# A change to a kernel

A Trainium2 kernel in raw Bass. Each change is traced through the code before it is run; then its result is given, and at the end why.

## The inputs

From the reference program:

~~~python
D_MODEL = 1024
BATCH = 1
SEQ = 256
DEPTH = 2
GRID_W = 64
CTX_LEN = 256
N_HEADS = 16
HEAD_DIM = D_MODEL // N_HEADS
NA_ROWS = 8
NA_COLS = 16
CONV_WIDTH = 3
FFN_HIDDEN = -(-8 * D_MODEL // (3 * 256)) * 256
EPS = 1e-6
NEG_INF = -1e30
DEPTH_2 = 1
N_ATTN_HEADS = 8
ATTN_HEAD_DIM = 64
KV_LATENT = 256
N_IDX_HEADS = 8
IDX_HEAD_DIM = 32
TOPK_MAX = 256
Q_BLOCK = 128
N_RWKV_HEADS = 8
RWKV_HEAD_DIM = 64
DECAY_LORA = 64
AAA_LORA = 64
GATE_LORA = 160
N_GROUPS = 4
EXPERTS_PER_GROUP = 8
N_EXPERTS = N_GROUPS * EXPERTS_PER_GROUP
D_EXPERT = 512
TOP_K_EXPERTS = 2
NORM_EPS = 1e-6
GN_EPS = 64e-5
ATTN_W = N_ATTN_HEADS * ATTN_HEAD_DIM
RWKV_W = N_RWKV_HEADS * RWKV_HEAD_DIM
IDX_Q_W = N_IDX_HEADS * IDX_HEAD_DIM
SHIFT_W = 3 * RWKV_W + DECAY_LORA + AAA_LORA + GATE_LORA
IN_SPLITS = (ATTN_W, KV_LATENT, IDX_Q_W, IDX_HEAD_DIM, N_IDX_HEADS, SHIFT_W, D_MODEL, D_MODEL)
IN_W = ATTN_W + KV_LATENT + IDX_Q_W + IDX_HEAD_DIM + N_IDX_HEADS + SHIFT_W + 2 * D_MODEL
def setup_inputs(seed=0):
    out = dict(first_inputs(seed))
    for name, value in second_inputs(seed + 1).items():
        if name != "x":
            out[name + "_2"] = value
    return out
def setup_inputs(seed=0):
    import zlib
    import numpy as np
    out = dict(_drawn_inputs(seed))
    spreads = {}
    factors = {'attn_q_norm': 8.0,
     'attn_k_norm': 8.0,
     'attn_rpb': 60.301,
     'mix_norm_g_2': 4.759,
     'kv_norm_g_2': 64.0,
     'q_norm_g_2': 64.0,
     'k_norm_g_2': 64.0,
     'rwkv_w2_2': 52.704,
     'rwkv_a0_2': 8.0,
     'rwkv_a2_2': 3.239,
     'rwkv_k_k_2': 64.0,
     'rwkv_k_a_2': 8.0,
     'rwkv_r_k_2': 2.752,
     'rwkv_ln_w_2': 64.0,
     'rwkv_ln_b_2': 64.0,
     'moe_norm_g_2': 22.905,
     'router_expert_bias_2': 64.0,
     'rwkv_w0_2': 8.0}
    for name, (base, spread) in spreads.items():
        noise = np.random.default_rng([zlib.crc32(name.encode()), seed]).standard_normal(out[name].shape)
        drawn = base * np.exp(spread * noise) if base else spread * noise
        out[name] = __import__('jax').numpy.asarray(drawn.astype(out[name].dtype))
    for name, factor in factors.items():
        out[name] = (out[name] * factor).astype(out[name].dtype)
    return out
~~~

## The kernel

This version passes the check below. Parts that the changes do not touch are left out, as marked.

~~~python
from contextlib import ExitStack
import numpy as np
import concourse.bass as bass
from concourse import mybir
F32 = mybir.dt.float32
ALU = mybir.AluOpType
ACT = mybir.ActivationFunctionType
AX = mybir.AxisListType
P = 128
D = 1024
KD = D // P
SEQ = 256
# ... lines 13 to 23 left out
NE = 32
EPG = 8
CAP = 32
EG = P // CAP
NGR = NE // EG
# ... lines 29 to 56 left out
GU_LANDED, DN_LANDED, END_LANDED = (4, 1, 2, 3), (5, 8, 9), 10
# ... lines 58 to 73 left out
    before, total = {}, 0
# ... lines 75 to 79 left out
def plan_stream():
    plan, owners, count, shared = {}, [], [0] * 11, {}
    for name, n, size, ring, _ in STREAM:
        first = []
        d = LANDED.get(name, 0)
        o0 = OFFSET.get(name, 0)
        for s in range(min(n, ring)):
            a, b = o0 + s * size, o0 + (s + 1) * size
            hit = [o for o in owners if o[0] < b and a < o[1]] + [shared[k] for k in (s + d,) if k in shared]
            first.append(max(hit, key=lambda o: o[2])[3:] if hit else None)
        plan[name] = dict(n=n, size=size, ring=ring, first=first, base=list(count))
        for s in range(min(n, ring)):
            last = max(i for i in range(n) if i % ring == s)
            a, b = o0 + s * size, o0 + (s + 1) * size
            owners = [o for o in owners if not (a <= o[0] and o[1] <= b)]
            owners.append((a, b, len(plan) * 1000 + last, name, last))
            shared[s + d] = owners[-1]
            count[s + d] += 16 * (last // ring + 1)
        if name == "fin0":
            owners.append((FOLD_H, FOLD_W + 4096, len(plan) * 1000 + n - 1, name, n - 1))
        if name == "fout0":
            owners.append((FOLD_T, RING - 2048, len(plan) * 1000 + n - 1, name, n - 1))
        if name == "fin1":
            owners.append((16384, 20480, len(plan) * 1000 + n - 1, name, n - 1))
        if name == "qkv":
            owners.append((0, 16384, len(plan) * 1000 + n - 1, name, n - 1))
        if name == "wout":
            owners.append((GATE_STORE, RING, len(plan) * 1000, name, 0))
    plan["end"] = list(count)
    return plan
# ... lines 110 to 127 left out
def build(nc, xin, ada, cond, vecs, consts, colmask, dist, reset, rpb, rank_c, W, out):
    plan = plan_stream()
    MMB = count_products()
    with ExitStack() as ctx:
# ... lines 132 to 134 left out
        def sem(name):
            if name not in sems:
                sems[name] = ctx.enter_context(nc.semaphore(name))
            return sems[name]
        ring = sb("ring", RING)
        X = sb("X", 4096)
        A = sb("A", 20480)
        C = sb("C", NCONST)
        V = sb("V", NVEC)
        MOD = sb("MOD", 3 * 96)
        AB = sb("AB", 6 * 16)
        CS = sb("CS", 24)
        RN = sb("RN", 512)
        CM = sb("CM", 64)[:, :]
        SC = sb("SC", 1152 + 3 * D)
        CR = SC[:, 1152:1152 + 3 * D]
        SC3 = sb("SC3", 60)
        TAB = sb("TAB", 4)
        PS = ctx.enter_context(nc.psum_tensor("PS", [P, 8, 512], F32))
        def con(name, a=0, b=None):
            w = dict(CONSTS)[name]
            return C[:, COFF[name] + a:COFF[name] + (w if b is None else b)]
        def vec(name, a=0, b=None):
            w = dict(VECS)[name]
            return V[:, VOFF[name] + a:VOFF[name] + (w if b is None else b)]
        ident, ones, bo64 = con("ident"), con("ones"), con("bo64")
        eps, gn_eps, eps_q = (con("eps", i, i + 1) for i in range(3))
        def slot(stage, s, a, b, p0=0, p1=P):
            o = OFFSET.get(stage, 0) + plan[stage]["size"] * (s % plan[stage]["ring"])
            return ring[p0:p1, o + a:o + b]
        def slot_landed(eng, stage, s, turn=0):
            r = s % plan[stage]["ring"] + LANDED.get(stage, 0)
            eng.wait_ge(sem(f"landed{r}"), plan[stage]["base"][r] + 16 * (turn + s // plan[stage]["ring"] + 1))
        def gate_up_slot(k, a, b):
# ... lines 169 to 180 stand in the diff
            o = layer * 96 + chunk * 2 + cond
            return MOD[:, o:o + 1]
        def mod2(layer, c0):
            return MOD[:, layer * 96 + 2 * c0:layer * 96 + 2 * (c0 + 8)].rearrange("p (k c) -> p k c", c=2)
        NORMS = [(0, 0, 2, 0), (24, 0, 2, 0), (0, 1, 2, 0), (24, 1, 1, 0), (0, 2, 1, 1), (24, 2, 1, 1)]
        HB = [0]
        for nn in NORMS:
            HB.append(HB[-1] + 8 * nn[2])
        H = A[:, 0:4096]
        RES = [("cout", 16, 0, 2), ("fout0", 40, 0, 2), ("aout", 16, 1, 1), ("fout1", 40, 1, 1),
               ("wout", 16, 2, 1)]
        RB, _r = {}, 0
        for stage, _, _, s2 in RES:
            RB[stage] = _r
            _r += 8 * s2
        RB["end"] = _r
        def ahead(n):
            u = A[:, 8192:8192 + KD * AHEAD] if n == 1 else SC[:, 3200 - KD * AHEAD:3200]
            return u.rearrange("p (k t) -> p k t", t=AHEAD)
        def ahead_bias(n):
            return SC3[:, 40 + n:41 + n]
        def first_half(n, s):
            return 1 - s if n == 1 else s
        def h_of(k, T):
            return H[:, k * T:(k + 1) * T]
        def squares(n):
            return SC[:, 0:2048] if n == 5 else H
        def normed(n):
            return XE if n == 5 else H
# ... lines 210 to 253 left out
        BIAS1 = X[:, 2048:4096].rearrange("p (h t) -> p h t", h=HEADS2)
        BIAS0 = A[:, 14848:15872].rearrange("p (h t) -> p h t", h=HEADS2)
        RR, RK, RV = A[:, 2816:3840], A[:, 3840:4864], A[:, 4864:5888]
        DF = A[:, 16384:20224]
        WW, AA, GG, KK = A[:, 6912:7936], A[:, 7936:8960], A[:, 8960:9984], A[:, 9984:11008]
        TS, RNK, BB = A[:, 11008:12032], A[:, 12032:13056], A[:, 13056:14080]
        BON, LL, EE, RST = A[:, 14080:15104], A[:, 15104:16128], A[:, 16128:17152], A[:, 17152:18176]
        BT, KT, VT = TS, RNK, LL
        ABT, AKT, RBT, RKT = WW, AA, EE, RST
        TI, TIT = A[:, 18176:19200], A[:, 19200:20224]
        RKP, EN = TI, TIT
        PX, MXS = X[:, 2048:3072], [X[:, 3072:4096], SC[:, 0:1024]]
        YY = BB
        OR = SC[:, 2048:3072]
        RHS, SA, ST = SC[:, 0:256], SC[:, 256:512], SC[:, 512:1024]
        DC = SC[:, 1024:1040]
        HM = [SC[:, 128 + 256 * e:384 + 256 * e] for e in range(EG)]
        SGM, CWB = SC[:, 1152:2176], SC[:, 2176:3200]
        CTB = SC[0:NE, 3264:3520]
        PICK = SC[0:NE, 3520:4032].rearrange("p (e t) -> p e t", e=EG)
        XT = XE.rearrange("p (t d) -> p t d", t=2)
        YS, XG, HF = SC[:, 128:1152], SC[:, 1152:2176], SC[:, 2176:2688]
        PG = SC[:, 2688:2944].rearrange("p (t s) -> p t s", t=2)
        PTS = SC[:, 2944:3200]
        WPG = SC[:, 3264:3520].rearrange("p (t s) -> p t s", t=2)
        UPPER, IOTA = SC[:, 4032:4160], SC[:, 4160:4160 + CAP]
        RANK = SC[:, 0:64].rearrange("p (t e) -> p t e", t=2)
        IND = SC[:, 64:128].rearrange("p (t e) -> p t e", t=2)
        FLAG = ctx.enter_context(nc.sbuf_tensor("FLAG", [P, 1], mybir.dt.int32))
        LG = SC[:, 3264:3392].rearrange("p (t e) -> p t e", t=2)
# ... lines 284 to 289 stand in the diff
        H4 = H.rearrange("p (k s t) -> p k s t", k=KD, s=2)
        HID4 = HID[:, 0:KF * 512].rearrange("p (k s t) -> p k s t", k=KF, s=2)
        FT = [A[:, 0:2816].rearrange("p (k t) -> p k t", k=11),
              ring[:, FOLD_T:FOLD_T + 2816].rearrange("p (k t) -> p k t", k=11), HID4[:, 0:11, 0, :],
              ring[:, FOLD_T + 2816:FOLD_T + 5632].rearrange("p (k t) -> p k t", k=11)]
        FS = [ring[:, o:o + 1408].rearrange("p (k m) -> p k m", k=11) for o in FOLD_S]
        FHK = ring[:, 0:4096].rearrange("p (i k t) -> p i k t", i=4, k=4)
        FWK = [ring[:, 4096 + 2048 * b:6144 + 2048 * b].rearrange("p (i k m) -> p i k m", i=4, k=4) for b in range(2)]
        FWV = [ring[:, 8192 + 4096 * q:12288 + 4096 * q].rearrange("p (i k m) -> p i k m", i=4, k=4) for q in range(2)]
        H2 = A[:, 0:2048].rearrange("p (k s t) -> p k s t", k=KD, s=2)
        F1T = A[:, 2048:4096].rearrange("p (i k t) -> p i k t", i=4, k=4)
        F1W = [A[:, 9728:13824].rearrange("p (i k m) -> p i k m", i=4, k=4),
               ring[:, 16384:20480].rearrange("p (i k m) -> p i k m", i=4, k=4)]
        F1H = [HID[:, 512 * j:512 * j + 512].rearrange("p (q t) -> p q t", q=4) for j in range(11)]
        F1G = ST3[:, 0:2, :].rearrange("p b (s g t) -> p (b s) g t", s=2, g=2)
        FOUT1_BANKS = (3, 4, 5, 2)
        F1_GROUPS = {1: 0, 3: 1, 6: 2, 8: 3}
        FOUT1_GROUPS = {m: m + 4 for m in range(KD)}
        FIRST_KV = X[:, 3072:3328]
        GATE, UP, FIRST = ST3[:, 0, :], ST3[:, 1, :], ST3[:, 2, 0:256]
        SG = ring[:, GATE_STORE:RING].rearrange("p (m t) -> p m t", m=KD)
        TM = SC[:, 0:512]
        MG = XE
        RT = SC[:, 3392:3776]
        CMB = SC[:, 3200:3264].rearrange("p (t e) -> p t e", t=2)
        HSQ = SC[:, 0:1024].rearrange("p (b t) -> p b t", b=2)
        MX8 = SC[:, 1040:1056].rearrange("p (b t) -> p b t", b=2)
        NX, NMN, SMN = SC3[:, 16:20], SC3[:, 20:24], SC3[:, 24:28]
        GAIN_Q = [TAB[:, 2:3], TAB[:, 3:4]]
# ... lines 319 to 379 left out
        def count_of(eng):
            eng.wait_ge(sem("counted"), 1)
            return eng.value_load(FLAG[0:1, 0:1], min_val=0, max_val=SEQ)
        block = ctx.enter_context(nc.Block())
        @block.sync
        def _(sp):
            def load(stage, n):
                pl = plan[stage]
                s = n % pl["ring"]
                size = W[stage].shape[2]
                o = OFFSET.get(stage, 0) + s * pl["size"]
                sp.dma_start(ring[:, o:o + size], W[stage][n]).then_inc(
                    sem(f"landed{s + LANDED.get(stage, 0)}"), 16)
            sp.wait_ge(sem("vecs_in"), 16)
            sp.wait_ge(sem("consts_in"), 16)
            sig = {name: k for name, _, _, _, k in STREAM}
            def consumed(name, i):
                if name == "qkv":
                    if i < 2:
                        sp.wait_ge(sem("hn_mm"), 4 * (i + 1))
                    else:
                        sp.wait_ge(sem("v_mm"), (3, 9, 15, 21)[i - 2])
                elif name == "kvup":
                    sp.wait_ge(sem("va_mm"), 2)
                elif name == "gsig":
                    sp.wait_ge(sem("sig_mm"), i + 1)
                else:
                    sp.wait_ge(sem("product"), MMB[name] + (sig[name] * (i + 1)))
            for name, n, size, rg, k in STREAM:
                if name == "wout":
                    consumed("gsig", 7)
                for i in range(min(n, rg)):
                    prev = plan[name]["first"][i]
                    if prev is not None:
                        consumed(*prev)
                    if name in ("qkv", "win") and i == 5:
                        groups = PG_BASE[2 if name == "qkv" else 3]
                        sp.wait_ge(sem("ada_step"), ada_steps(groups))
                    load(name, i)
                if name == "ada0":
                    sp.dma_start(V[:, V_LATER:NVEC], vecs[:, V_LATER:NVEC]).then_inc(sem("vecs_in"), 16)
                    sp.dma_start(C[:, C_LATER:NCONST], consts[:, C_LATER:NCONST]).then_inc(sem("consts_in"), 16)
# ... lines 422 to 424 left out
            def source(stack, trip, i, period):
                if isinstance(trip, int):
                    return W[stack][trip * period + i]
                return W[stack][bass.ds(trip * period + i, 1), :, :].rearrange("a p n -> p (a n)")
            def gate_up_load(trip, n, d):
                sp.dma_start(GU_BUF[d], source("gu", trip, 4 * n + d, 12)).then_inc(sem(f"landed{GU_LANDED[d]}"), 16)
            def down_load(trip, n, q):
                sp.dma_start(DN_BUF[(n + q) % 3], source("dn", trip, 4 * n + q, 12)).then_inc(
                    sem(f"landed{DN_LANDED[(n + q) % 3]}"), 16)
            def turn_loads(trip, n, first=False):
                if first:
                    for h in range(2):
                        sp.wait_ge(sem("gu_free"), h + 1)
                        sp.dma_start(GU_BUF[0][:, 4096 * h:4096 * h + 4096], W["gu"][4][:, 4096 * h:4096 * h + 4096]).then_inc(
                            sem(f"landed{GU_LANDED[0]}"), 16)
                else:
                    sp.wait_ge(sem("gu_free"), trip * 21 + (7 * n - 5))
                    gate_up_load(trip, n, 0)
                sp.wait_ge(sem("gu_free"), trip * 21 + (7 * n - 3))
                gate_up_load(trip, n, 1)
                sp.wait_ge(sem("dn_free"), trip * 9 + (3 * n - 2))
                down_load(trip, n - 1, 3)
                sp.wait_ge(sem("gu_free"), trip * 21 + (7 * n - 1))
                gate_up_load(trip, n, 2)
                sp.wait_ge(sem("gu_mm"), trip * 3 + n)
                gate_up_load(trip, n, 3)
                for q in range(2):
                    sp.wait_ge(sem("dn_free"), trip * 9 + (3 * n - 1 + q))
                    down_load(trip, n, q)
                sp.wait_ge(sem("dn_mm"), trip * 3 + (n + 1))
                down_load(trip, n, 2)
            sp.wait_ge(sem("o_rwkv"), 1)
            gate_up_load(0, 0, 0)
            for q in range(3):
                down_load(0, 0, q)
            consumed("branch", 3)
            gate_up_load(0, 0, 1)
            consumed("wout", 0)
            gate_up_load(0, 0, 2)
            consumed("wout", 1)
            gate_up_load(0, 0, 3)
            turn_loads(0, 1, first=True)
# ... lines 467 to 475 stand in the diff
                sp.wait_ge(sem("y_out"), 2 * c + 2)
                sp.dma_start(out[:, c * 512:(c + 1) * 512], X[:, c * 512:(c + 1) * 512]).then_inc(sem("stored"), 16)
            sp.wait_ge(sem("stored"), 64)
        @block.gpsimd
        def _(pool):
            def group_loads(n, parts=range(PARTS)):
                for q in parts:
                    if n:
                        before = ada_steps(n - 1)
                        pool.wait_ge(sem("ada_step"), before + (q + 1) * (ada_steps(n) - before) // PARTS)
                    pool.dma_start(ADA[q], ada[n * PARTS + q]).then_inc(sem(f"ada_in{q}"), 16)
            slot_landed(pool, "ada0", 3)
            pool.dma_start(CR[:, 0:2 * D], cond[:, 0:2 * D]).then_inc(sem("cond_in"), 16)
            group_loads(0)
            def fold_conv(i):
                w = slot("conv", i, 0, 2048).rearrange("p (k g m) -> p g k m", k=KD, g=2)
                a11, a12, a21, a22 = w[:, 0, 0:4], w[:, 0, 4:8], w[:, 1, 0:4], w[:, 1, 4:8]
                f = CFW[i % 2]
                n = 4 * (i - 1)
                slot_landed(pool, "conv", i)
                pool.wait_ge(sem("product"), MMB["ada0"] + 5 if i < 2 else MMB["conv"] + 3 * (i - 1))
                pool.tensor_tensor(f[0], a21, a22, ALU.add).then_inc(sem("cv_sums"), 1)
                pool.wait_ge(sem("cv_sums"), n + 1)
                pool.tensor_tensor(f[1], f[0], a11, ALU.subtract).then_inc(sem("cv_sums"), 1)
                pool.wait_ge(sem("cv_sums"), n + 2)
                pool.tensor_tensor(f[3], a12, f[1], ALU.subtract).then_inc(sem("cv_sums"), 1)
                pool.tensor_tensor(f[2], a11, a21, ALU.subtract).then_inc(sem("cv_sums"), 1)
            for i in range(1, 12):
                fold_conv(i)
# ... lines 505 to 525 left out
            def fold_weights(s):
# ... lines 527 to 532 left out
                elif s == 2:
# ... lines 534 to 601 left out
            def fold_fin1(j):
# ... lines 603 to 608 left out
                elif j > 2:
# ... lines 610 to 650 left out
        def _(act):
# ... lines 652 to 732 left out
            def head_norm(i, bank):
# ... lines 734 to 736 left out
                elif i < 10:
                    act.wait_ge(sem("hn_mm"), i + 1)
                elif i < 16:
                    act.wait_ge(sem("folded"), folded_kv((i - 10) // 2, 3 + 2 * (i % 2)))
                elif i < 20:
# ... lines 742 to 791 left out
            def act_gathered():
                def turn(it, last=False):
                    act.wait_ge(sem("gu_mm"), it + 1)
                    act.activation(HF, PS[:, 0, :], ACT.Silu).then_inc(sem("m_silu"), 1)
                    if not last:
# ... lines 797 to 802 left out
                    if last:
                        for r in (0, 2):
                            act.wait_ge(sem("dn_free"), 3 * (NGR - 1) + r + 1)
                            act.activation(YS[:, r * 256:(r + 1) * 256], PS[:, 2 - r, 0:256], ACT.Copy).then_inc(sem("ys_act"), 1)
                        return
                    act.wait_ge(sem("dn_mm"), it + 2)
                    act.activation(YS[:, 0:512], PS[:, 2, :], ACT.Copy).then_inc(sem("ys_act"), 1)
# ... lines 810 to 814 left out
                with act.Fori(1, NGR - 1) as it:
                    turn(it)
                turn(NGR - 1, last=True)
            def act_dense():
# ... lines 819 to 827 left out
                with act.Fori(0, NGR - 1) as it:
                    weights(it)
                    for i in range(4 * EG - 1):
                        act.wait_ge(sem("gud_mm"), it * (4 * EG - 1) + (i + 1))
                        silu(i % EG)
                    act.wait_ge(sem("gu_mm"), it + 1)
                    silu(EG - 1)
                weights(NGR - 1)
                for i in range(16 * EG):
                    act.wait_ge(sem("gud_mm"), (NGR - 1) * (4 * EG - 1) + (i + 1))
                    silu(i % EG)
# ... lines 839 to 1022 left out
        def _(pe):
# ... lines 1024 to 1085 left out
            def h_wait(n, k, s=0):
                if n == 0 and k % 2:
                    pe.wait_ge(sem("h_odd"), s * KD // 2 + k // 2 + 1)
                elif n == 0:
# ... lines 1090 to 1098 left out
            def conv_in_folded():
# ... lines 1100 to 1105 left out
                for i in range(1, 12):
# ... lines 1107 to 1117 left out
                    elif i == 2:
# ... lines 1119 to 1130 left out
            def conv_out_folded():
# ... lines 1132 to 1145 left out
                for q in range(1, 4):
# ... lines 1147 to 1153 left out
                    elif q == 2:
# ... lines 1155 to 1173 left out
            def ffn_in_folded():
# ... lines 1175 to 1185 left out
                for s in range(1, 22):
# ... lines 1187 to 1197 left out
                    elif s == 2:
# ... lines 1199 to 1396 left out
                    if tt == 0 and hp >= 2:
                        pe.wait_ge(sem("o_att"), hp - 1)
                    for kc in range(4):
                        for h in range(2):
                            mm = pe.matmul(PS[64 * h:64 * h + 64, 6 + hp % 2, tt * P:(tt + 1) * P],
                                           V1[:, kc, (2 * hp + h) * 64:(2 * hp + h + 1) * 64],
                                           p_na(2 * p + h)[:, kc * P:(kc + 1) * P], start=(kc == 0), stop=(kc == 3))
                    mm.then_inc(sem("pv_att"), 1)
                for p in range(pairs):
                    if 1 <= p < pairs - 2:
                        na_scores(p + 2)
                    turn(2 * p)
                    if p == 0:
                        na_scores(2)
                        pe.wait_ge(sem("folded"), folded_kv(6, 5))
                    turn(2 * p + 1)
                    if p >= 1:
                        pv(p - 1)
                pv(pairs - 1)
            def pe_gathered():
                def gather(half):
                    for c in range(4 * half, 4 * half + 4):
                        for t in range(2):
                            mm = pe.matmul(PS[:, 2 + half, (c % 4) * P:(c % 4) * P + P], XT[:, t, c * P:(c + 1) * P],
                                           PG[:, t, :], start=(t == 0), stop=(t == 1))
                    mm.then_inc(sem("gathered"), 1)
                def scatter(features=range(KD)):
                    for m in features:
                        mm = pe.matmul(PS[:, 4 + m // 2, (m % 2) * SEQ:(m % 2 + 1) * SEQ], YS[:, m * P:(m + 1) * P], PTS,
# ... lines 1426 to 1440 stand in the diff
                    pe.wait_ge(sem("ys_dve" if r % 2 else "ys_act"), NGR + r // 2)
                    scatter((2 * r, 2 * r + 1))
                def down(n, q, half):
                    for e in range(EG):
                        mm = pe.matmul(PS[CAP * e:CAP * (e + 1), 2 + half, :], HF[:, q * P + e * CAP:q * P + (e + 1) * CAP],
# ... lines 1446 to 1457 stand in the diff
                            gate_up_landed(pe, trip, n, k // 2)
                        for g in range(2):
                            for e in range(EG):
                                w = e * D + g * 512
                                mm = pe.matmul(PS[CAP * e:CAP * (e + 1), g, :], XG[:, k * P + e * CAP:k * P + (e + 1) * CAP],
# ... lines 1463 to 1473 stand in the diff
                    pe.wait_ge(sem("h_made"), it + 1)
                    for q in range(4):
                        mm = pe.transpose(PS[:, 0, q * P:(q + 1) * P], HF[:, q * P:(q + 1) * P], ident)
                    mm.then_inc(sem("ht_mm"), 1)
                    pe.wait_ge(sem("pcw_made"), it + 1)
                    for t in range(2):
                        mm = pe.transpose(PS[:, 1, t * P:(t + 1) * P], WPG[:, t, :], ident)
                    mm.then_inc(sem("pt_mm"), 1)
                    if not last:
                        gather(1)
                    pe.wait_ge(sem("hf_done"), it + 1)
                    if not last:
                        pe.wait_ge(sem("xg_act"), it + 2)
# ... lines 1487 to 1495 stand in the diff
                        down(n, q, 0)
                        down(n, q, 1).then_inc(sem("dn_free" if q < 3 else "dn_mm"), 1)
                pe.wait_ge(sem("xt_copied"), 4)
                pe.wait_ge(sem("place"), 3)
                gather(0)
                gather(1)
                turn(0, 0, first=True)
                with pe.Fori(0, 2) as trip:
                    for n in range(1, 4):
                        turn(trip, n)
                turn(0, NGR - 1, last=True)
            def pe_dense():
                pe.wait_ge(sem("combined"), 1)
                for t in range(2):
                    mm = pe.transpose(PS[0:NE, 5, t * P:(t + 1) * P], CMB[:, t, :], ident)
                mm.then_inc(sem("cmb_mm"), 1)
                pe.wait_ge(sem("xt_copied"), 4)
                for c in range(KD):
                    for t in range(2):
                        o = (c % 2) * SEQ + t * P
                        mm = pe.transpose(PS[:, c // 2, o:o + P], XT[:, t, c * P:(c + 1) * P], ident)
                mm.then_inc(sem("xt_mm"), 1)
                pe.wait_ge(sem("cmb_copied"), 1)
                pe.wait_ge(sem("zeros"), 6)
                pe.wait_ge(sem("xt_copied"), 8)
                def turn(trip, n, last=False):
                    it = trip * 3 + n
                    def gate_up(e, q, r=0):
                        pe.wait_ge(sem("hm_done"), it * 16 + (16 * r + EG * q + e + 1))
                        for g in range(2):
                            for k in range(KD):
                                if k % 2 == 0 and e == 0 and q == 0 and g == 0 and r == 0:
                                    gate_up_landed(pe, trip, n, k // 2)
                                w = e * D + g * 512 + q * 128
                                mm = pe.matmul(PS[:, e, g * 256:g * 256 + 256], gate_up_slot(k, w, w + 128),
# ... lines 1531 to 1536 stand in the diff
                        for e in range(EG):
                            pe.wait_ge(sem("hm_done"), it * 16 + (EG * q + e + 5))
                            for m in range(KD):
                                w = e * D + m * 128
                                mm = pe.matmul(PS[:, 4 + m // 2, (m % 2) * 256:(m % 2) * 256 + 256],
                                               down_slot(n, q, w, w + 128), HM[e], start=False, stop=False,
                                               skip_group_check=True)
# ... lines 1544 to 1550 stand in the diff
                            pe.wait_ge(sem("hm_done"), it * 16 + (16 * r + EG * q + e + 5))
# ... lines 1552 to 1558 stand in the diff
                    pe.wait_ge(sem("hm_done"), it * 16 + 4)
                    for e in range(EG):
                        mm = pe.matmul(PS[:, e // 2, (e % 2) * 256:(e % 2) * 256 + 256], PICK[:, e, :], CTB,
                                       start=True, stop=True)
                        if e % 2:
                            mm.then_inc(sem("cw_mm"), 1)
                    pe.wait_ge(sem("cw_copied"), it * 2 + 2)
                    for r in range(4 if last else 1):
# ... lines 1567 to 1576 stand in the diff
                        turn(trip, n)
                turn(0, NGR - 1, last=True)
            pe.wait_ge(sem("zeros"), 2)
            ada_first(0)
            norm_sums(0)
            ada_first(1)
            norm_spread(0)
            keep_on(4, 4)
            ada_first(2)
            keep_on(4, 4)
            ada_first(3)
            ada_columns()
            keep_on(4, 2)
            conv_in_folded()
            conv_out_folded()
            ffn_in_folded()
            ffn_out_folded()
            for i in range(10):
                if i % 4 == 0:
                    slot_landed(pe, "qkv", i // 4)
                if i == 0:
                    norm_ahead(2, lambda k: slot("qkv", 0, k * 512, k * 512 + 128))
                    continue
                if i >= 3:
                    pe.wait_ge(sem("hn_done"), i - 2)
                T = HN[i][2]
                for k in range(KD):
                    if i == 1 or i == 8:
                        h_wait(2, k, i // 8)
# ... lines 1606 to 1616 left out
            for f in range(7):
# ... lines 1618 to 1629 left out
                elif f == 1:
# ... lines 1631 to 1699 left out
            for i in range(12):
                if 4 <= i < 8:
                    copied(i - 4)
                elif i >= 8:
# ... lines 1704 to 1821 left out
            def level_first(lv, b):
# ... lines 1823 to 1826 left out
                elif lv == 1:
# ... lines 1828 to 1859 left out
            for c in range(NCH):
# ... lines 1861 to 1883 left out
                elif c == 2:
# ... lines 1885 to 1969 left out
        def _(dve):
# ... lines 1971 to 1979 left out
            dve.memset(SC3[:, 1:2], 0.0).then_inc(sem("hm_done"), 4)
            link(dve.tensor_scalar(GAIN_Q[0], vec("qk1", 0, 1), -1.0, None, ALU.mult))
            link(dve.tensor_scalar(GAIN_Q[1], vec("qk2", 0, 1), -1.0, None, ALU.mult))
            dve.memset(PS[:, 0, :], 0.0).then_inc(sem("zeros"), 2)
# ... lines 1984 to 2057 left out
            def ffn_out_folded():
# ... lines 2059 to 2075 left out
                for i in range(4):
# ... lines 2077 to 2093 left out
                    last = PS[:, b, 256:512] if i < 3 else PS[:, 0, 0:256]
                    dve.tensor_tensor(UP[:, 256:512], UP[:, 256:512], last, ALU.add).then_inc(sem("folded"), 1)
# ... lines 2096 to 2264 left out
            def places(it):
                for t in range(2):
                    experts = RANK[:, t, it * EG:(it + 1) * EG] if isinstance(it, int) else RANK[:, t, bass.ds(it * EG, EG)]
                    dve.tensor_tensor(PG[:, t, :].rearrange("p (e s) -> p e s", s=CAP),
                                      IOTA.unsqueeze(1).to_broadcast([P, EG, CAP]),
                                      experts.unsqueeze(2).to_broadcast([P, EG, CAP]),
                                      ALU.is_equal).then_inc(sem("place"), 1)
            def dve_gathered():
                def weighted(it):
                    for t in range(2):
                        shares = CMB[:, t, it * EG:(it + 1) * EG] if isinstance(it, int) else CMB[:, t, bass.ds(it * EG, EG)]
                        ins = dve.tensor_tensor(WPG[:, t, :].rearrange("p (e s) -> p e s", s=CAP),
                                                PG[:, t, :].rearrange("p (e s) -> p e s", s=CAP),
                                                shares.unsqueeze(2).to_broadcast([P, EG, CAP]), ALU.mult)
                    ins.then_inc(sem("pcw_made"), 1)
                def turn(it, after=True):
                    dve.wait_ge(sem("m_silu"), it + 1)
                    dve.tensor_tensor(HF, HF, PS[:, 1, :], ALU.mult).then_inc(sem("h_made"), 1)
                    dve.wait_ge(sem("gathered"), it * 2 + 4)
                    dve.tensor_copy(XG[:, 512:1024], PS[:, 3, :]).then_inc(sem("xg_dve"), 1)
                    dve.wait_ge(sem("pt_mm"), it + 1)
                    dve.wait_ge(sem("place"), it * 2 + 5)
                    weighted(it + 1)
                    if after:
                        dve.wait_ge(sem("pcw_made"), it + 2)
                        places(it + 2)
                    dve.wait_ge(sem("dn_mm"), it + 2)
                    dve.tensor_copy(YS[:, 512:1024], PS[:, 3, :]).then_inc(sem("ys_dve"), 1)
                def last_copy(r):
                    if r == 1:
                        dve.wait_ge(sem("dn_free"), 3 * (NGR - 1) + 2)
                    else:
                        dve.wait_ge(sem("dn_mm"), NGR + 1)
                    dve.tensor_copy(YS[:, r * 256:(r + 1) * 256], PS[:, 3 if r == 1 else 1, 0:256]).then_inc(sem("ys_dve"), 1)
                dve.wait_ge(sem("place"), 3)
                weighted(0)
                dve.wait_ge(sem("gathered"), 2)
                dve.wait_ge(sem("pcw_made"), 1)
                places(1)
                for b in range(4):
                    dve.memset(PS[:, 4 + b, :], 0.0).then_inc(sem("zeros"), 1)
                turn(0)
                with dve.Fori(1, NGR - 2) as it:
                    turn(it)
                turn(NGR - 2, after=False)
# ... lines 2310 to 2317 stand in the diff
            def dve_dense():
                dve.wait_ge(sem("cmb_mm"), 1)
                dve.tensor_copy(CTB, PS[0:NE, 5, 0:SEQ]).then_inc(sem("cmb_copied"), 1)
                dve.wait_ge(sem("cmb_copied"), 1)
                for b in range(4):
                    dve.memset(PS[:, 4 + b, :], 0.0).then_inc(sem("zeros"), 1)
                def hidden(it, r, q, e):
                    i = 16 * r + EG * q + e
                    dve.wait_ge(sem("m_silu"), it * 16 + (i + 1))
                    if e == 0 and q == 0:
                        if r:
# ... lines 2329 to 2335 stand in the diff
                            dve.wait_ge(sem("dn_free"), it * 3 + q)
# ... lines 2337 to 2343 stand in the diff
                        sem("cmb_copied"), 1)
                    dve.wait_ge(sem("cw_copied"), it * 2 + 2)
                    for r in range(4 if isinstance(it, int) else 1):
                        for q in range(4):
                            for e in range(EG):
                                hidden(it, r, q, e)
                with dve.Fori(0, NGR - 1) as it:
                    turn(it)
                turn(NGR - 1)
                dve.wait_ge(sem("dn_mm"), NGR + 1)
                for m in range(KD):
                    add_output(m)
            norm_root(0)
            dve.wait_ge(sem("stat_done"), 2)
            for s in range(2):
                for k in range(KD):
                    dve.tensor_tensor(H4[:, k, s, :], X[:, s * 2048 + k * SEQ:s * 2048 + (k + 1) * SEQ],
                                      PS[:, 7, s * SEQ:(s + 1) * SEQ], ALU.mult).then_inc(sem("scaled"), 1)
            ada_first()
            dve.memset(SC3[:, 4:5], 0.0).then_inc(sem("mod_ready"), 1)
            dve.wait_ge(sem("scaled"), 2 * KD)
            for s in range(2):
                for k in range(1, KD, 2):
                    a = 2 * k + s
                    dve.tensor_scalar(H4[:, k, s, :], H4[:, k, s, :], AB[:, a:a + 1], mod(0, k, s), ALU.mult,
                                      ALU.add).then_inc(sem("h_odd"), 1)
            link(dve.memset(A[:, 9216:9732], 0.0))
            def halves(ap):
                return ap.rearrange("p (s t) -> p s t", s=2)
# ... lines 2373 to 2382 left out
            def conv_out_folded():
# ... lines 2384 to 2401 left out
                for q in range(1, 4):
# ... lines 2403 to 2422 left out
                    last = PS[:, 0, 0:256] if q == 3 else PS[:, b, 256:512]
                    dve.tensor_tensor(d1[:, 256:512], d1[:, 256:512], last, ALU.add).then_inc(sem("cv_folded"), 1)
# ... lines 2425 to 2766 left out
def host_consts():
    c = np.zeros((P, NCONST), np.float32)
# ... lines 2769 to 2794 left out
def kernel(**inp):
# ... lines 2796 to 2802 left out
    def shift_cols(w, axis):
        r_, k_, v_, wl, al, gl = np.split(w, [512, 1024, 1536, 1600, 1664], axis=axis)
        pad = np.zeros(w.shape[:axis] + (96,) + w.shape[axis + 1:], w.dtype)
# ... lines 2806 to 2832 left out
    lora = cat([cat([a["rwkv_w2_2"][0], a["rwkv_a2_2"][0]], 0), a["rwkv_g2_2"][0][:128],
                cat([a["rwkv_g2_2"][0][128:], np.zeros((96, 512), np.float32)], 0)], 1)[None]
    ga, gr, ba, br = (tiles(w, 1) for w in (g_a, g_r, a["w_branch_attn_2"][0], a["w_branch_rwkv_2"][0]))
    wg, wu, wd = a["expert_w_gate_2"][0], a["expert_w_up_2"][0], a["expert_w_down_2"][0]
    gu = cat([wg, wu], 2).reshape(NGR, EG, 4, 2, P, D).transpose(0, 2, 4, 3, 1, 5).reshape(NGR * 4, P, 8192)
    dn = wd.reshape(NGR, EG, 4, P, D).transpose(0, 2, 3, 1, 4).reshape(NGR, 4, P, 4096)
    last = wd.reshape(NGR, EG, 4, P, 4, 256)[-1:].transpose(0, 4, 3, 2, 1, 5).reshape(1, 4, P, 4096)
    dn = cat([dn[:-1], last], 0)
    W = {
# ... lines 2842 to 2849 left out
        "gu": gu, "dn": dn.reshape(NGR * 4, P, 4096),
# ... lines 2851 to 2866 left out
    Wap = {k: give(f"w_{k}", v) for k, v in W.items()}
# ... lines 2868 to 2878 left out
~~~

## The check

Each version is built for the chip and then run in the instruction-level simulator with its race detector on. The run must end, and the outputs must be finite and agree with the reference within bounds. A version can fail by a data race, a semaphore race, a deadlock, NaN or inf, wrong values, a read of memory that it has not written, or a refusal by the build. The simulator fills memory that was never written with NaN and refuses most reads of bytes that still belong to an earlier tile.

## Change 1, to the kernel above

~~~diff
--- before.py
+++ after.py
@@ -169,12 +169,21 @@
             return GU_BUF[k // 2][:, k % 2 * 4096 + a:k % 2 * 4096 + b]
         def down_slot(n, q, a, b):
             return DN_BUF[(n + q) % 3][:, a:b]
+        def end_slot(r, a, b):
+            return END_BUF[:, a:b] if r == 3 else down_slot(NGR - 1, r, a, b)
+        def last_hidden(q, e):
+            return HL[:, (EG * q + e) * 256:(EG * q + e) * 256 + 256]
         def gate_up_landed(eng, trip, n, d):
             r = GU_LANDED[d]
             eng.wait_ge(sem(f"landed{r}"), trip * 48 + (plan["end"][r] + 16 * (n + 1) + (16 if d == 0 and n else 0)))
         def down_landed(eng, trip, n, q):
             r = DN_LANDED[(n + q) % 3]
             eng.wait_ge(sem(f"landed{r}"), trip * 64 + (plan["end"][r] + 16 * ((4 * n + q) // 3 + 1)))
+        def last_landed(eng, r):
+            if r < 3:
+                down_landed(eng, 0, NGR - 1, r)
+            else:
+                eng.wait_ge(sem(f"landed{GU_LANDED[0]}"), plan["end"][GU_LANDED[0]] + 16 * (NGR + 2))
         def end_landed(eng):
             eng.wait_ge(sem(f"landed{END_LANDED}"), plan["end"][END_LANDED] + 16)
         def mod(layer, chunk, cond):
@@ -284,6 +293,8 @@
         LT = SC[0:36, 3776:4032]
         GU_BUF = [A[:, 0:8192], ring[:, 0:8192], ring[:, 8192:16384], ring[:, 16384:24576]]
         DN_BUF = [A[:, 8192:12288], A[:, 12288:16384], A[:, 16384:20480]]
+        END_BUF = GU_BUF[0][:, 0:4096]
+        HL = DN_BUF[(NGR - 1) % 3]
         ST3 = A[:, 15360:16896].rearrange("p (b t) -> p b t", b=3)
         FH4 = ring[:, FOLD_H:FOLD_H + 4096].rearrange("p (i k t) -> p i k t", i=4, k=4)
         FW4 = [ring[:, FOLD_W + 2048 * b:FOLD_W + 2048 * (b + 1)].rearrange("p (i k m) -> p i k m", i=4, k=4) for b in range(2)]
@@ -467,9 +478,9 @@
             with sp.Fori(0, 2) as trip:
                 for n in range(2, 5):
                     turn_loads(trip, n)
-            sp.wait_ge(sem("dn_free"), 3 * (NGR - 1) + 1)
-            end = DN_BUF[(NGR - 1 + 3) % 3]
-            sp.dma_start(end[:, 0:3072], W["dn"][4 * NGR - 1][:, 0:3072]).then_inc(sem(f"landed{DN_LANDED[(NGR - 1 + 3) % 3]}"), 16)
+            sp.wait_ge(sem("gu_free"), 7 * (NGR - 1) + 2)
+            end = END_BUF
+            sp.dma_start(end[:, 0:3072], W["dn"][4 * NGR - 1][:, 0:3072]).then_inc(sem(f"landed{GU_LANDED[0]}"), 16)
             sp.dma_start(end[:, 3072:4096], W["dn"][4 * NGR - 1][:, 3072:4096]).then_inc(
                 sem(f"landed{END_LANDED}"), 16)
             for c in range(4):
@@ -1426,15 +1437,16 @@
                                        start=False, stop=False, skip_group_check=True)
                     mm.then_inc(sem("scattered"), 1)
                 def down_columns(r):
-                    down_landed(pe, 0, NGR - 1, r)
+                    last_landed(pe, r)
                     for q in range(4):
                         if r == 3 and q == 3:
+                            scatter_columns(2)
                             end_landed(pe)
                         for e in range(EG):
                             w = (q * EG + e) * 256
                             mm = pe.matmul(PS[CAP * e:CAP * (e + 1), (2, 3, 0, 1)[r], 0:256],
                                            HF[:, q * P + e * CAP:q * P + (e + 1) * CAP],
-                                           down_slot(NGR - 1, r, w, w + 256),
+                                           end_slot(r, w, w + 256),
                                            start=(q == 0), stop=(q == 3), tile_position=(0, CAP * e))
                     mm.then_inc(sem("dn_free" if r < 3 else "dn_mm"), 1)
                 def scatter_columns(r):
@@ -1446,12 +1458,19 @@
                                        down_slot(n, q, e * D + half * 512, e * D + half * 512 + 512),
                                        start=(q == 0), stop=(q == 3), tile_position=(0, CAP * e))
                     return mm
+                def scatter_turn(it):
+                    pe.wait_ge(sem("ys_act"), it)
+                    pe.wait_ge(sem("ys_dve"), it)
+                    pe.wait_ge(sem("zeros"), 6)
+                    scatter()
                 def turn(trip, n, first=False, last=False):
                     it = trip * 3 + n
                     pe.wait_ge(sem("xg_act"), it + 1)
                     if not first:
                         pe.wait_ge(sem("pts_copied"), it)
                     for k in range(KD):
+                        if last and k == 6:
+                            scatter_turn(it)
                         if k == 4:
                             pe.wait_ge(sem("xg_dve"), it + 1)
                         if k % 2 == 0:
@@ -1463,11 +1482,8 @@
                                                gate_up_slot(k, w, w + 512), start=(k == 0), stop=(k == KD - 1),
                                                tile_position=(0, CAP * e))
                         mm.then_inc(sem("gu_free" if k < KD - 1 else "gu_mm"), 1)
-                    if not first:
-                        pe.wait_ge(sem("ys_act"), it)
-                        pe.wait_ge(sem("ys_dve"), it)
-                        pe.wait_ge(sem("zeros"), 6)
-                        scatter()
+                    if not first and not last:
+                        scatter_turn(it)
                     if not last:
                         pe.wait_ge(sem("place"), it * 2 + 5)
                         gather(0)
@@ -1487,9 +1503,13 @@
                         pe.wait_ge(sem("xg_dve"), it + 2)
                     if last:
                         pe.wait_ge(sem("pts_copied"), NGR)
-                        for r in range(4):
-                            down_columns(r)
-                            scatter_columns(r)
+                        down_columns(0)
+                        down_columns(1)
+                        scatter_columns(0)
+                        down_columns(2)
+                        scatter_columns(1)
+                        down_columns(3)
+                        scatter_columns(3)
                         return
                     for q in range(4):
                         down_landed(pe, trip, n, q)
@@ -1531,6 +1551,8 @@
                                                XE[:, k * SEQ:(k + 1) * SEQ], start=(k == 0), stop=(k == KD - 1))
                                 if e == EG - 1 and q == 3 and g == 1 and k < KD - 1 and not last:
                                     mm.then_inc(sem("gu_free"), 1)
+                                if e == EG - 1 and q == 3 and g == 1 and k == 1 and r == 3:
+                                    mm.then_inc(sem("gu_free"), 2)
                         mm.then_inc(sem("gu_mm" if e == EG - 1 and q == 3 and not last else "gud_mm"), 1)
                     def down(q):
                         down_landed(pe, trip, n, q)
@@ -1544,7 +1566,7 @@
                         mm.then_inc(sem("dn_free" if q < 3 else "dn_mm"), 1)
                     def down_columns(q, r):
                         if q == 0:
-                            down_landed(pe, trip, n, r)
+                            last_landed(pe, r)
                         if q == 3 and r == 3:
                             end_landed(pe)
                         for e in range(EG):
@@ -1552,7 +1574,8 @@
                             for m in range(2 * r, 2 * r + 2):
                                 w = (q * EG + e) * 256 + (m % 2) * 128
                                 mm = pe.matmul(PS[:, 4 + m // 2, (m % 2) * 256:(m % 2) * 256 + 256],
-                                               down_slot(n, r, w, w + 128), HM[e], start=False, stop=False,
+                                               end_slot(r, w, w + 128), last_hidden(q, e) if r == 3 else HM[e],
+                                               start=False, stop=False,
                                                skip_group_check=True)
                         mm.then_inc(sem("cmb_mm" if q < 3 else "dn_free" if r < 3 else "dn_mm"), 1)
                     pe.wait_ge(sem("cmb_copied"), it + 2)
@@ -1567,10 +1590,13 @@
                         for q in range(4):
                             for e in range(EG):
                                 gate_up(e, q, r)
-                            if last:
+                            if last and r < 3:
                                 down_columns(q, r)
-                            else:
+                            elif not last:
                                 down(q)
+                    if last:
+                        for q in range(4):
+                            down_columns(q, 3)
                 turn(0, 0)
                 with pe.Fori(0, 2) as trip:
                     for n in range(1, 4):
@@ -2310,8 +2336,8 @@
                 dve.wait_ge(sem("m_silu"), NGR)
                 dve.tensor_tensor(HF, HF, PS[:, 1, :], ALU.mult).then_inc(sem("h_made"), 1)
                 for m in range(KD):
-                    if m in (2, 6):
-                        last_copy(m // 2)
+                    if m in (0, 4):
+                        last_copy(m // 2 + 1)
                     if m % 2 == 0:
                         dve.wait_ge(sem("scattered"), NGR - 1 + m // 2 + 1)
                     add_output(m)
@@ -2329,7 +2355,7 @@
                             dve.wait_ge(sem("dn_free"), 3 * (NGR - 1) + r)
                         else:
                             dve.wait_ge(sem("dn_mm"), it + 1)
-                    elif e == 0:
+                    elif e == 0 and r < 3:
                         if isinstance(it, int):
                             dve.wait_ge(sem("cmb_mm"), 1 + 3 * r + q)
                         else:
@@ -2337,7 +2363,7 @@
                     sg = SGM[:, e * 256:e * 256 + 256]
                     dve.tensor_tensor(sg, sg, CWB[:, e * 256:(e + 1) * 256], ALU.mult).then_inc(sem("place"), 1)
                     dve.wait_ge(sem("place"), it * 16 + (i + 4))
-                    dve.tensor_tensor(HM[e], sg, PS[:, e, 256:512], ALU.mult).then_inc(sem("hm_done"), 1)
+                    dve.tensor_tensor(last_hidden(q, e) if r == 3 else HM[e], sg, PS[:, e, 256:512], ALU.mult).then_inc(sem("hm_done"), 1)
                 def turn(it):
                     one = slice(it * EG, (it + 1) * EG) if isinstance(it, int) else bass.ds(it * EG, EG)
                     dve.tensor_copy(PICK, ident[0:NE, one].unsqueeze(2).to_broadcast([NE, EG, P])).then_inc(
~~~

### Trace

1. The hunks, in order.
 - Helpers: `end_slot`, `last_hidden`, and `last_landed`, which waits on `landed4` for r = 3.
 - Buffers: `END_BUF` = A[0:4096], the lower half of GU_BUF[0]; `HL` = DN_BUF[7 % 3 = 1] = A[12288:16384].
 - SP: the last down load goes to END_BUF, after `gu_free` ≥ 51 instead of a `dn_free` wait.
 - PE gathered: `down_columns` reads `end_slot`; `scatter_columns(2)` sits inside `down_columns(3)`; the old scatter of the last turn moves to k == 6; downs and scatters are staggered.
 - PE dense: a `gu_free` increment of 2; the r = 3 downs come after all its gate-ups and read HL.
 - DVE: `last_copy` moves to m = 0 and 4; hidden r = 3 writes HL and loses its `cmb_mm` wait.

2. Is END_BUF free when the DMA writes it? In gathered, each turn gives seven `gu_free` increments (k = 0..6), so turns 0 to 6 give 49. Turn 7 gives 50 at k = 0 and 51 at k = 1. `gate_up_slot` uses `GU_BUF[k // 2]`, so k = 0 and 1 are the only readers of GU_BUF[0]. The Trainium skill's tensor engine page states that MATMULs start and end in program order, so 51 means all those reads are done.

3. The count on `landed4`: one load for turn 0, two halves for turn 1, then one each for turns 2 to 7, which makes 9 loads or 144. `gate_up_landed` for n = 7, d = 0 asks 16*8 + 16 = 144, which agrees. The end load makes 160, and `last_landed(3)` asks 16*(8+2) = 160. Could it mix with the load before it? PE waits for 144 before the k = 0 matmul that leads to 51, so the end DMA starts only after. Columns 3072:4096 count on `landed10`, and q = 3 reads them behind `end_landed`; q = 0..2 reach only w + 256 = 3072. Both parts are covered.

4. The DN buffers without the old load. Global index 4n+q goes to slot (n+q) % 3. Index 28 goes to slot 1, wanting 16*(28//3+1) = 160, the tenth load of indices 1, 4, ..., 28. Indices 29 and 30 follow likewise. Index 31 no longer touches slot 1, and r = 3 no longer waits on it.

5. The moved scatter, gathered turn 7. At k == 6 PE waits `ys_act` ≥ 7, `ys_dve` ≥ 7, `zeros` ≥ 6. Could these need something PE issues later? The seventh `ys_act` comes at the end of ACT turn 6 after `dn_mm` ≥ 8; the seventh `ys_dve` ends DVE `turn(6, after=False)`, also after `dn_mm` 8, with `gathered` ≥ 16 (2 + 7*2 = 16). PE gave all of that in turn 6. Neither engine needs `gu_mm` 8 first. PTS for this scatter is covered by `pts_copied` ≥ 7 at the head of the turn.

6. Does that scatter disturb the open gate-up group? Gate-up is in banks 0 and 1, the scatter in banks 4 to 7, and `first_mm` clears only its own bank by the Trainium skill's PSUM page. The scatter adds with start False onto zeroed banks as before. The `scattered` count is still 7 after turn 7's scatter, and the scatter, now issued earlier on PE, precedes the later overwriting of PTS and YS no less than before.

7. The staggered tail on PE. `dn_free` stands at 21.
 - `down_columns(0)`: bank 2, 22. `down_columns(1)`: bank 3, 23.
 - `scatter_columns(0)`: needs `ys_act` 8; ACT takes it at `dn_free` ≥ 21+0+1 = 22 from bank 2.
 - `down_columns(2)`: bank 0, 24. `scatter_columns(1)`: needs `ys_dve` 8.
 - `down_columns(3)`: bank 1; before q = 3 it runs `scatter_columns(2)`, needing `ys_act` 9, which ACT gives at `dn_free` ≥ 24 from bank 0.
 - `dn_mm` becomes 9, then `scatter_columns(3)` needs `ys_dve` 9.

8. Does DVE meet that order? At m = 0 it runs `last_copy(1)` at `dn_free` ≥ 23 from bank 3, giving `ys_dve` 8, then waits `scattered` 8 and adds outputs 0 and 1. At m = 2 it waits `scattered` 9. At m = 4 it runs `last_copy(3)` at `dn_mm` ≥ 9: PE reaches 9 through `scatter_columns(2)`, which needs only ACT, and through DMA waits. So DVE may sit there without a cycle. Then it gives `ys_dve` 9 and waits `scattered` 10; at m = 6 it waits 11, which follows `ys_dve` 9. No wait closes a loop.

9. Bank collisions in the tail. ACT reads bank 2 while PE writes 3; DVE reads bank 3 while PE writes 4 or 0; ACT reads bank 0 while PE writes 5 or 1. `add_output(m)` works on bank 4 + m//2 after the scatter of that bank, if its hidden body keeps to the printed layout. Banks 0 and 1 were released by `hf_done` 8 and `pts_copied` 8; bank 2 by `xg_act` 8 and `ys_act` 7, bank 3 by `xg_dve` 8 and `ys_dve` 7.

10. YS and the interrupted group. ACT and DVE write YS column blocks only after `dn_free` 22, 23, 24 or `dn_mm` 9, all behind the full scatter at k == 6. Each `scatter_columns(r)` reads only block r. The `mm` in `down_columns` is local, so the nested scatter does not replace the instruction that gets `dn_mm`.

11. Dense `gu_free`. Seven turns give 49; the last turn gave none. Now the matmul e = 3, q = 3, g = 1, k = 1, r = 3 adds 2, making 51. All earlier matmuls on GU_BUF[0], k = 0 included, end by then, and only k = 2..7 remain. `r == 3` occurs only in the last turn, where the other increment is excluded by `not last`, so one instruction does not get two.

12. Dense HL, 16 tiles of 256 = 4096 columns. DN_BUF[1] is last read by the r = 0 downs. Does DVE wait for them? hidden(7, 3, 0, 0) waits `dn_free` ≥ 21 + 3 = 24, given by the q = 3 down of r = 2. PE also waited for the DMA into slot 1 before reading it, so both DMA and reads are ordered before the write.

13. The lost `cmb_mm` wait for r = 3 guarded reuse of HM per q. HL gives every (q, e) its own columns, so nothing is reused. SGM and PS[:, e] reuse still pass through `gate_up`, which waits `hm_done` ≥ 112 + 16r + 4q + e + 1, meaning the hidden four steps back is done. For r < 3 the largest `cmb_mm` wait is 1 + 6 + 3 = 10 against 1 + 9 given.

14. Dense r = 3 on PE: sixteen gate-ups, then the downs. The gate-ups of q = 1 need hidden q = 0, which needs 24, already issued. The last down asks `hm_done` 112 + 48 + 12 + 3 + 5 = 180, against 4 + 112 + 64 = 180. The end DMA at 51 follows the last gate-up, and the downs wait 160. `dn_mm` 9 then releases the output adds.

15. The new operands are fp32 SBUF slices as matmul inputs and one SBUF DVE output with a single PSUM input, all legal. The riskiest access is the end DMA into A[0:4096] during turn 7; `sp.wait_ge(sem("gu_free"), 7 * (NGR - 1) + 2)` closes it in both paths. No fault was met; the forecast is that the version passes.

Verdict before the run: it passes the check (chance of passing: 94 in 100).

### Result

The version passed the check. It also gave the right result on a Trainium2 chip.

## Why change 1 passed

A near version failed with a semaphore race:

~~~text
SemaphoreRace: PE (I-8910) waits for semaphore $111 landed8 >= 208, which can be met by SP (I-485) (incremented it to 208) and also by SP (I-505) (incremented it to 224): on hardware the wait may pass after either.
~~~

From that version to this one:

~~~diff
--- before.py
+++ after.py
@@ -180,4 +180,9 @@
             r = DN_LANDED[(n + q) % 3]
             eng.wait_ge(sem(f"landed{r}"), trip * 64 + (plan["end"][r] + 16 * ((4 * n + q) // 3 + 1)))
+        def last_landed(eng, r):
+            if r < 3:
+                down_landed(eng, 0, NGR - 1, r)
+            else:
+                eng.wait_ge(sem(f"landed{GU_LANDED[0]}"), plan["end"][GU_LANDED[0]] + 16 * (NGR + 2))
         def end_landed(eng):
             eng.wait_ge(sem(f"landed{END_LANDED}"), plan["end"][END_LANDED] + 16)
@@ -476,5 +481,5 @@
             sp.wait_ge(sem("gu_free"), 7 * (NGR - 1) + 2)
             end = END_BUF
-            sp.dma_start(end[:, 0:3072], W["dn"][4 * NGR - 1][:, 0:3072]).then_inc(sem(f"landed{DN_LANDED[(NGR - 1 + 3) % 3]}"), 16)
+            sp.dma_start(end[:, 0:3072], W["dn"][4 * NGR - 1][:, 0:3072]).then_inc(sem(f"landed{GU_LANDED[0]}"), 16)
             sp.dma_start(end[:, 3072:4096], W["dn"][4 * NGR - 1][:, 3072:4096]).then_inc(
                 sem(f"landed{END_LANDED}"), 16)
@@ -1433,5 +1438,5 @@
                     mm.then_inc(sem("scattered"), 1)
                 def down_columns(r):
-                    down_landed(pe, 0, NGR - 1, r)
+                    last_landed(pe, r)
                     for q in range(4):
                         if r == 3 and q == 3:
@@ -1562,5 +1567,5 @@
                     def down_columns(q, r):
                         if q == 0:
-                            down_landed(pe, trip, n, r)
+                            last_landed(pe, r)
                         if q == 3 and r == 3:
                             end_landed(pe)
~~~

The risky change is when the last down load is issued. It used to wait for `dn_free` ≥ 3·7+1 = 22, which PE gives after the r = 0 downs and so after its own wait for their weights. It now waits for `gu_free` ≥ 7·7+2 = 51, reached at k = 1 of the last gate-up (in the dense path, of its final one). In the gathered path that is before the r = 0 wait.

The near version still counted this early load on `DN_LANDED[(NGR - 1 + 3) % 3]`, which is `landed8`, the semaphore of index 28. PE's r = 0 wait adds 16·((4·7+0)//3+1) = 160 to a base of 48, inferred from the message, giving 208. SP's I-485 brings the count to 208 and I-505 to 224, and nothing held I-505 behind that wait or behind the completion of I-485. The repair takes only the end load off `landed8` and the race goes with it, so I-505, the later increment, is the end load and I-485 is index 28, the load before it on that semaphore. The message supplies this rule; the DMA skill page likewise warns against two DMAs in flight sharing a semaphore.

This version counts the load on `landed{GU_LANDED[0]}`. PE's last earlier wait there is base + 144, before the k = 0 matmul. That precedes the increment to 51, so the end load cannot satisfy it. `last_landed` asks base + 16·10 = 160, which nine earlier loads and this one supply. The chip run also gave the right result.

The trace in hindsight. The forecast was right. Step 3 decided it: nine loads make 144 on `landed4`, PE waits for that before the matmul that leads to 51, and the end load makes 160. Step 4 notes that index 31 has left slot 1 but does not mention the race that sharing `landed8` would cause; step 15 names the buffer rather than the counter as the riskiest point. One sentence of step 14 is loose: the end DMA at 51 does not follow the whole last gate-up but is released at its k = 1, as step 11 says; k = 2..7 read other buffers, so no harm follows. Step 9 rests on the left-out body of `add_output`, and step 6 on left-out ACT lines for the rewriting of PTS. The pass settles those doubts for the paths that ran; which of the gathered and dense paths ran is not printed.

To carry over. When a DMA is moved to an earlier release point, check that every earlier wait on the semaphore it increments is already passed before that point, or that the increments which that wait counts are complete before it; a free destination buffer does not show this.
